# A change to a kernel

A Trainium2 kernel in Tile. Each change is traced through the code before it is run; then its result is given, and at the end why.

## The inputs

From the reference program:

~~~python
D_MODEL = 1024
BATCH = 1
SEQ = 256
DEPTH = 1
GRID_W = 64
CTX_LEN = 256
HEAD_DIM = 64
A_HEADS = 8
A_KV_HEADS = 2
A_GROUP = A_HEADS // A_KV_HEADS
WINDOW = 128
BLOCK = 128
A_SCALE = HEAD_DIM ** -0.5
MLA_HEADS = 8
MLA_NOPE = 64
MLA_ROPE = 32
MLA_V = 64
MLA_Q_LORA = 384
MLA_KV_LORA = 256
MLA_SCALE = (MLA_NOPE + MLA_ROPE) ** -0.5
A_Q_W = A_HEADS * HEAD_DIM
A_KV_W = A_KV_HEADS * HEAD_DIM
PROJ_SPLITS = (A_Q_W, A_Q_W + A_KV_W, A_Q_W + 2 * A_KV_W, A_Q_W + 2 * A_KV_W + MLA_Q_LORA,
               A_Q_W + 2 * A_KV_W + MLA_Q_LORA + MLA_KV_LORA)
PROJ_WIDTH = A_Q_W + 2 * A_KV_W + MLA_Q_LORA + MLA_KV_LORA + MLA_ROPE
MIX_WIDTH = A_HEADS * HEAD_DIM + MLA_HEADS * MLA_V
N_EXPERTS = 32
TOP_K = 4
D_FF = 1024
SWIGLU_LIMIT = 7.0
SWIGLU_ALPHA = 1.702
MOE_BLOCK = 256
ROPE_BASE = 10000.0
EPS = 1e-6
NEG_INF = -1e30
kernel_name = 'hybrid_swa_mla_moe_dit_layer'
_drawn_inputs = setup_inputs
def setup_inputs(seed: int = 0) -> dict:
    key = jax.random.key(seed)
    ks = jax.random.split(key, 24)
    f32 = jnp.float32
    L, D = DEPTH, D_MODEL
    def nrm(k, shape, scale):
        return jax.random.normal(k, shape, f32) * scale
    return {
        'x': nrm(ks[0], (BATCH, SEQ, D), 1.0),
        'c': nrm(ks[1], (BATCH, D), 1.0),
        'ctx': nrm(ks[2], (BATCH, CTX_LEN, D), 1.0),
        'c_ctx': nrm(ks[3], (D,), 1.0),
        'w_ada': nrm(ks[4], (L, D, 6 * D), 0.5 * D ** -0.5),
        'b_ada': nrm(ks[5], (L, 6 * D), 0.02),
        'g_mix_pre': 1.0 + nrm(ks[6], (L, D), 0.1),
        'g_mix_post': 1.0 + nrm(ks[7], (L, D), 0.1),
        'w_in': nrm(ks[8], (L, D, PROJ_WIDTH), D ** -0.5),
        'sink': nrm(ks[9], (L, A_HEADS), 1.0),
        'g_q_a': 1.0 + nrm(ks[10], (L, MLA_Q_LORA), 0.1),
        'w_uq': nrm(ks[11], (L, MLA_Q_LORA, MLA_HEADS * (MLA_NOPE + MLA_ROPE)), MLA_Q_LORA ** -0.5),
        'g_kv_a': 1.0 + nrm(ks[12], (L, MLA_KV_LORA), 0.1),
        'w_ukv': nrm(ks[13], (L, MLA_KV_LORA, MLA_HEADS * (MLA_NOPE + MLA_V)), MLA_KV_LORA ** -0.5),
        'w_o': nrm(ks[14], (L, MIX_WIDTH, D), MIX_WIDTH ** -0.5),
        'g_ffn_pre': 1.0 + nrm(ks[15], (L, D), 0.1),
        'g_ffn_post': 1.0 + nrm(ks[16], (L, D), 0.1),
        'w_router': nrm(ks[17], (L, D, N_EXPERTS), D ** -0.5),
        'b_router': nrm(ks[18], (L, N_EXPERTS), 0.01),
        'w_gate_up': nrm(ks[19], (L, N_EXPERTS, D, 2 * D_FF), D ** -0.5),
        'b_gate_up': nrm(ks[20], (L, N_EXPERTS, 2 * D_FF), 0.02),
        'w_down': nrm(ks[21], (L, N_EXPERTS, D_FF, D), D_FF ** -0.5),
        'b_down': nrm(ks[22], (L, N_EXPERTS, D), 0.02),
    }
def setup_inputs(seed=0):
    import zlib
    import numpy as np
    out = dict(_drawn_inputs(seed))
    spreads = {}
    factors = {'sink': 8.0, 'b_gate_up': 8.0, 'b_down': 8.0, 'g_q_a': 3.477, 'b_router': 4.927}
    for name, (base, spread) in spreads.items():
        noise = np.random.default_rng([zlib.crc32(name.encode()), seed]).standard_normal(out[name].shape)
        drawn = base * np.exp(spread * noise) if base else spread * noise
        out[name] = jnp.asarray(drawn.astype(out[name].dtype))
    for name, factor in factors.items():
        out[name] = (out[name] * factor).astype(out[name].dtype)
    return out
~~~

## The kernel

This version passes the check below. Parts that the changes do not touch are left out, as marked.

~~~python
from contextlib import ExitStack
import concourse.bass as bass
import concourse.tile as tile
from concourse import mybir
from concourse._compat import with_exitstack
F32 = mybir.dt.float32
F32R = mybir.dt.float32r
BF16 = mybir.dt.bfloat16
I32 = mybir.dt.int32
U32 = mybir.dt.uint32
AF = mybir.ActivationFunctionType
ALU = mybir.AluOpType
AX = mybir.AxisListType
PSUM = bass.MemoryType.PSUM
SP = mybir.EngineType.SP
P = 128
D = 1024
KD = D // P
T = 256
NT = T // P
E = 32
TOPK = 4
FF = 1024
CAP = 64
# ... lines 25 to 31 stand in the diff
LIMIT = 7.0
ALPHA = 1.702
A_SCALE = 64 ** -0.5
B_SCALE = 96 ** -0.5
NEG = -1e30
HEADS_A = [0, 4, 1, 5, 2, 6, 3, 7]
C_ID = 0
C_FOLD = C_ID + P
C_M0 = C_FOLD + CAP
C_M1 = C_M0 + P
C_TRI = C_M1 + P
C_IOTA = C_TRI + P
C_I96 = C_IOTA + P
C_E32 = C_I96 + 3 * E
C_THR = C_E32 + E
C_EV = C_THR + 1
C_ONE = C_EV + 1
C_END = C_ONE + P
R_CA, R_SA, R_CB, R_SB = 0, 64, 128, 160
R_SINK = 192
# ... lines 52 to 59 stand in the diff
W0, W1, W2, W3 = 16, 4, 16, 6
@with_exitstack
def layer_kernel(ctx, tc, x, cx, cc, wadr, bada, grows, win0, winB, winC, winD, wuqa, wuqb, wukv, wo, wr, wexp, bgu, bgx, bdn, cols, rows, consts, out):
    nc = tc.nc
    V, S, G, PE = nc.vector, nc.scalar, nc.gpsimd, nc.tensor
    cst = ctx.enter_context(tc.tile_pool(name="cst", bufs=1))
    ring = ctx.enter_context(tc.tile_pool(name="ring", bufs=R1))
    sm = ctx.enter_context(tc.tile_pool(name="sm", bufs=2))
    def slot():
        return ring.tile([P, 2048], F32, name="slot", tag="slot")
    def held(i):
        return cst.tile([P, 2048], F32, name="slot2", tag=f"held{i}")
    xt = [cst.tile([P, D], F32, name=f"xt{t}") for t in range(NT)]
    con = cst.tile([P, C_END], F32, name="con")
    col = cst.tile([P, G_END], F32, name="col")
    ccs = cst.tile([P, KD, 2], F32, name="ccs")
    posm = [cst.tile([P, E], F32, name=f"posm{t}") for t in range(NT)]
    wtok = [cst.tile([P, E], F32, name=f"wtok{t}") for t in range(NT)]
    vpost = cst.tile([P, D], F32, name="vpost")
    stM = ExitStack()
    stM.enter_context(tc.manual_schedule(engines={SP}))
    nc.sync.dma_start(ccs, cc)
    nc.sync.dma_start(con, consts)
    ident = con[:, C_ID:C_ID + P]
    fold = con[:, C_FOLD:C_FOLD + CAP]
    iota = con[:, C_IOTA:C_IOTA + P]
    mh = cst.tile([P, 8], F32, name="mh")
    G.memset(mh, -0.5)
    ident_b = cst.tile([P, P], BF16, name="ident_b")
    V.tensor_copy(ident_b, ident)
    tri_b = cst.tile([P, P], BF16, name="tri_b")
    V.tensor_copy(tri_b, con[:, C_TRI:C_TRI + P])
    ones_b = cst.tile([P, P], BF16, name="ones_b")
    V.memset(ones_b, 1.0)
    def rsqrt_mean(ss, n, r2=None):
        r = sm.tile([P, 1], F32, name="rstd", bufs=4)
        V.tensor_scalar(r, ss, 1.0 / n, EPS, op0=ALU.mult, op1=ALU.add)
        if r2 is None:
            r2 = sm.tile([P, 1], F32, name="rstd2", bufs=4)
        G.tensor_tensor(r2, r, mh[:, 0:1], op=ALU.pow)
        return r2
    flip = [0]
    def evac(o, i):
# ... lines 103 to 105 left out
        else:
            S.copy(o, i)
    def split(hi, lo, src, late=False, eng=V):
        a = S.copy(hi, src)
        b = eng.tensor_tensor(lo, src, hi.bitcast(F32), op=ALU.subtract)
# ... lines 111 to 113 left out
    def mm3(o, lhs, rhs, start, stop):
        lh, ll = lhs
        rh, rl = rhs
        PE.matmul(o, lh, rh, start=start, stop=False, skip_group_check=True)
        PE.matmul(o, lh, rl, start=False, stop=False, skip_group_check=True)
        PE.matmul(o, ll, rh, start=False, stop=stop, skip_group_check=True)
# ... lines 120 to 123 left out
    pqa = stA.enter_context(tc.tile_pool(name="pqa", bufs=1))
    stB = ExitStack()
    pq = stB.enter_context(tc.tile_pool(name="pq", bufs=1))
    stC = ExitStack()
    pc = stC.enter_context(tc.tile_pool(name="pc", bufs=1))
    stP = ExitStack()
    ps = stP.enter_context(tc.tile_pool(name="ps", bufs=1, space=PSUM))
    stQ = ExitStack()
    psb = stQ.enter_context(tc.tile_pool(name="psb", bufs=1, space=PSUM))
# ... lines 133 to 139 left out
    S.copy(onesr, con[:, C_ONE:C_ONE + P])
    mask_b = pqa.tile([P, 2 * P], BF16, name="mask_b")
    V.tensor_copy(mask_b, con[:, C_M0:C_M0 + 2 * P])
    row = pqa.tile([P, NT, R_END], F32, name="row")
# ... lines 144 to 149 left out
    ex = sm.tile([P, KD, 2], F32, name="ex", bufs=1)
    S.activation(ex, ccs, AF.Exp, scale=-1.0)
    V.tensor_scalar(ex, ex, 1.0, None, op0=ALU.add)
    V.reciprocal(ex, ex)
    silu = cst.tile([P, KD, 2], F32, name="silu")
    V.tensor_tensor(silu, ccs, ex, op=ALU.mult)
    silu4 = cst.tile([P, KD, 4], F32R, name="silu4")
    siluz = cst.tile([P, KD, 4], F32, name="siluz")
    V.memset(siluz, 0.0)
    V.tensor_copy(siluz[:, :, 0:2], silu)
    S.copy(silu4[:, :, 0:2], silu)
    V.tensor_tensor(silu4[:, :, 2:4], silu, silu4.bitcast(F32)[:, :, 0:2], op=ALU.subtract)
    mod = cst.tile([P, 2, KD, 2], F32, name="mod")
    st1 = ExitStack()
    p1 = st1.enter_context(tc.tile_pool(name="p1", bufs=1, side="right"))
    def load_ada(i):
        w = slot().rearrange("p (k c) -> p k c", c=D)
# ... lines 167 to 173 left out
    scr = slot().rearrange("p (j d) -> p j d", j=2)
    def norm_r(w, j, late=False):
        src = toks[w][j][0]
        ss = sm.tile([P, 1], F32, name="ss", bufs=4)
        a = S.activation(scr[:, j], src, AF.Square, accum_out=ss)
# ... lines 179 to 181 left out
    def norm_t(w, j, r):
        src = toks[w][j][0]
        xn = src if w == 0 else scr[:, j]
        V.tensor_scalar(xn, src, r, None, op0=ALU.mult)
        for g in range(2):
            p_ = ptp()
            for k in range(4):
                PE.transpose(p_[:, k], xn[:, (g * 4 + k) * P:(g * 4 + k + 1) * P], ident)
            S.copy(xraw[2 * w + g][:, :, j], p_)
    def fetch(src, n):
        w = slot()
        nc.sync.dma_start(w[:, 0:n], src)
        return w
    def units(tags):
        def load(src, n, use, late=False, eng=V, w=None):
            if w is None:
                w = fetch(src, n)
            m = n // len(use)
            r = []
            for i, q in enumerate(use):
                ei = eng[i] if isinstance(eng, tuple) else eng
                pool, bufs = tags[q]
                pr = pool.tile([P, 2, 1152], F32R, name="ws" + q, tag="ws" + q, bufs=bufs)
                pr = [pr[:, 0, 0:m], pr[:, 1, 0:m]]
                split(pr[0], pr[1], w[:, i * m:(i + 1) * m], late, ei)
                r.append(pr)
            return r
        return load
# ... lines 210 to 222 left out
    def ada_mm(ch, s, last):
# ... lines 224 to 231 left out
        for k in range(2):
            for q in range(2):
                for n in range(2):
                    PE.matmul(pad[ch][n], silu4[:, 2 * s + k], us[k][q][:, n * 512:(n + 1) * 512],
                              start=(s == 0 and k == 0 and q == 0), stop=(last and k == 1 and q == 1),
                              skip_group_check=True)
# ... lines 238 to 256 left out
    V.tensor_tensor(mod, pmt[:, :, :, 0:2], col[:, G_ADA:G_ADA + 16].rearrange("p (a k) -> p a k", a=2)[:, :, :, None]
                    .to_broadcast([P, 2, KD, 2]), op=ALU.add)
    V.tensor_tensor(mod, mod, pmt[:, :, :, 2:4], op=ALU.add)
    asc = cst.tile([P, KD, 2], F32, name="asc")
    V.scalar_tensor_tensor(asc, mod[:, 1], 1.0, col[:, G_MPRE:G_MPRE + 8][:, :, None].to_broadcast([P, KD, 2]),
                           op0=ALU.add, op1=ALU.mult)
    hTs = []
    def mod_x(w):
        which = toks[w][0][1]
        hi = cst.tile([P, KD, 2, P], F32R, name=f"hTh{w}", tag=f"big{w}")
        for k in range(KD):
            xf = xraw[2 * w + k // 4][:, k % 4]
            sc, bi = asc[:, k, which:which + 1], mod[:, 0, k, which:which + 1]
            V.tensor_scalar(xf, xf, sc, bi, op0=ALU.mult, op1=ALU.add)
            S.copy(hi[:, k], xf)
            (G if k % 4 == 3 else V).tensor_tensor(hTl[w][:, k], xf, hi.bitcast(F32)[:, k], op=ALU.subtract)
        hTs.append((hi, hTl[w]))
# ... lines 274 to 278 left out
    wB = kview(load1(winB[0], 1152, "a", True) + load1(winB[1], 1152, "b", True, G), 288)
# ... lines 280 to 284 left out
    kTg = [kv_[:, 0:512], kv_[:, 512:1024]]
    qTg = [x_.rearrange("p (t j c) -> p t j c", t=NT, c=P) for x_ in halves(1024, 2)]
    def proj(w, ws, n):
        p_ = [pmm((P, n)) for j in range(2)]
# ... lines 289 to 292 left out
    def rope(pool, o, i, cos, sin, h, nh):
        a = pool.tile([P, nh, 2, h], F32, name=f"ra{h}{nh}", tag=f"ra{h}", bufs=1)
        b = pool.tile([P, nh, 2, h], F32, name=f"rb{h}{nh}", tag=f"rb{h}", bufs=1)
        cb = cos.rearrange("p (a h) -> p a h", h=h)[:, None].to_broadcast([P, nh, 2, h])
        V.tensor_tensor(a, i, cb, op=ALU.mult)
        for j in range(2):
            sb = sin.rearrange("p (a h) -> p a h", h=h)[:, j][:, None].to_broadcast([P, nh, h])
            V.tensor_tensor(b[:, :, j], i[:, :, 1 - j], sb, op=ALU.mult)
        o = a if o is None else o
        V.tensor_tensor(o, a, b, op=ALU.add)
        return o
    def lowrank(p_, n, dst, sl, gcol):
        ss = sm.tile([P, 1], F32, name="ss", bufs=4)
        cn = pc.tile([P, 384], F32, name="cn")
        S.activation(cn[:, 0:n], p_, AF.Square, accum_out=ss)
        r = rsqrt_mean(ss, n)
        V.tensor_scalar(cn[:, 0:n], p_, r, None, op0=ALU.mult)
        m = n // P
        pt = ptp((P, m, P))
        for k in range(m):
            PE.transpose(pt[:, k], cn[:, k * P:(k + 1) * P], ident)
        for k in range(m):
            g = col[:, gcol + k:gcol + k + 1]
            if dst is cqT:
                S.activation(dst[:, sl, k], pt[:, k], AF.Copy, scale=g)
                continue
            S.activation(dst[0][:, sl, k], pt[:, k], AF.Copy, scale=g)
            V.scalar_tensor_tensor(dst[1][:, sl, k], pt[:, k], g, dst[0].bitcast(F32)[:, sl, k], op0=ALU.mult,
                                   op1=ALU.subtract)
    def stage_b(i, p_):
        t = i - 2
        pv = p_[:, 128:256].rearrange("p (h d) -> p h d", h=2)
        S.copy(vg[:, i], pv)
        kag = pc.tile([P, 2, 2, 32], F32, name="kag")
        kin = p_[:, 0:128].rearrange("p (h a d) -> p h a d", h=2, a=2)
        if t >= 0:
            rope(pc, kag, kin, row[:, t, R_CA:R_CA + 64], row[:, t, R_SA:R_SA + 64], 32, 2)
            rope(sm, krt[:, i].rearrange("p (h a d) -> p h a d", h=1, a=2),
# ... lines 331 to 336 left out
        PE.transpose(pt, kag.rearrange("p h a d -> p (h a d)"), ident)
        split(kTg[0][:, i * P:(i + 1) * P], kTg[1][:, i * P:(i + 1) * P], pt)
    def stage_a(t, p_):
# ... lines 340 to 343 left out
        for j in range(4):
            PE.transpose(pt[:, j], qf[:, j * P:(j + 1) * P], ident)
        split(qTg[0][:, t], qTg[1][:, t], pt)
    ones_f = con[:, C_ONE:C_ONE + P]
    ada_n = [0]
    ada_q = []
    def ada_load(pool=None):
        ch, s = divmod(ada_n[0], 4)
        ada_n[0] += 1
        if s == 0:
            G.memset(accs[ch], 0.0)
            nc.sync.dma_start(accs[ch][0:1], bada[ch:ch + 1])
        w = slot() if pool is None else pool.tile([P, 2048], F32, name="ax", tag="ax", bufs=1)
        w = w.rearrange("p (k c) -> p k c", c=D)
        nc.sync.dma_start(w, wadr[8 + ch * 4 + s].rearrange("p (k c) -> p k c", c=D))
        ada_q.append((ch, s, w))
    def ada_do(n=1):
        for _ in range(n):
            ch, s, w = ada_q.pop(0)
            a = accs[ch]
            for k in range(2):
                sk = silu[:, 2 * s + k, 0:1]
                if (ch, s, k) in ADA_G:
                    S.activation(w[:, k], w[:, k], AF.Copy, scale=sk)
                    G.tensor_tensor(a, a, w[:, k], op=ALU.add)
                else:
                    V.scalar_tensor_tensor(a, w[:, k], sk, a, op0=ALU.mult, op1=ALU.add)
# ... lines 371 to 375 left out
        for j, p_ in enumerate(proj(w, wC, 256)):
# ... lines 377 to 386 left out
        for j, p_ in enumerate(proj(w, wB, 288)):
# ... lines 388 to 392 left out
    pA = proj(1, wA, 512)
    ada_do()
    ada_load(p1)
    pD = proj(1, wD, 384)
    ada_do()
    for j in range(2):
        stage_a(j, pA[j])
    for j in range(2):
        lowrank(pD[j], 384, cqT, j, G_QA)
    ws = kview(load1(None, 1024, "a", w=fkv), 512)
    def up(i, p_, ws):
        for k in range(2):
            mm3(p_, (ckvT[0][:, i, k], ckvT[1][:, i, k]), ws[k], k == 0, k == 1)
        return p_
    pk = [up(i, prow() if i < 2 else pmm(), ws) for i in range(4)]
    st1.close()
    stC.close()
    st2 = ExitStack()
    p2 = ctx.enter_context(tc.tile_pool(name="p2", bufs=1, side="right", reuse_waits="tile"))
    kTm = [[cst.tile([P, 4, 4 * P], F32R, name=f"kTm{i}", tag=f"big{i}") for i in range(2)],
           [p2.tile([P, 4, 4 * P], F32R, name=f"kTl{i}", tag=f"k{i}") for i in range(2)]]
    qTm = [p2.tile([P, 2, NT, 4, P], F32R, name=f"qTm{i}", tag=f"q{i}") for i in range(2)]
    av = st2.enter_context(tc.tile_pool(name="av", bufs=1, side="right", reuse_waits="tile"))
# ... lines 416 to 423 stand in the diff
        S.copy(k96[:, :, 0:64], pk[i].rearrange("p (h d) -> p h d", h=8))
        for g in range(2):
            pt = ptp((96, 4, P))
            for j in range(4):
                PE.transpose(pt[:, j], k96[:, g * 4 + j], ident)
            ks = slice(i * P, (i + 1) * P)
            split(kTm[0][g][0:96, :, ks], kTm[1][g][0:96, :, ks], pt)
    wq = [fuq[0][:, 0:768], fuq[0][:, 768:1536], fuq[1][:, 0:768]]
    q96 = {}
    def q_up(n, t):
        if n == 0:
            q96[t] = pqa.tile([P, 8, 96], F32, name="q96", tag="ct", bufs=2)
        pq_ = prow((P, 4, 96))
        for k in range(3):
            PE.matmul(pq_, cqT[:, t, k], wq[k][:, n * 384:(n + 1) * 384], start=(k == 0), stop=(k == 2))
        S.copy(q96[t][:, n * 4:n * 4 + 4, 0:64], pq_[:, :, 0:64])
        rope(sm, q96[t][:, n * 4:n * 4 + 4, 64:96].rearrange("p h (a d) -> p h a d", a=2),
             pq_[:, :, 64:96].rearrange("p h (a d) -> p h a d", a=2), row[:, t, R_CB:R_CB + 32],
             row[:, t, R_SB:R_SB + 32], 16, 4)
        pt = ptp((96, 4, P))
        for j in range(4):
            PE.transpose(pt[:, j], q96[t][:, n * 4 + j], ident)
        split(qTm[n][0:96, 0, t], qTm[n][0:96, 1, t], pt)
    wv = []
    def v_split():
        r = slot().bitcast(F32R)
        split(r[:, 0:1024], r[:, 1024:2048], fuq[1][:, 768:1792])
        wv.extend([[r[:, k * 512:(k + 1) * 512], r[:, 1024 + k * 512:1536 + k * 512]] for k in range(2)])
    def v_up(i):
        pv = up(i, prow(), wv).rearrange("p (h d) -> p h d", h=8)
        S.copy(vm[:, i], pv)
    y = []
    def open_y():
        stQ.close()
        psy = stP.enter_context(tc.tile_pool(name="psy", bufs=1, space=PSUM, reuse_waits="tile"))
# ... lines 459 to 461 left out
    def load_wo(i):
        w = slot()
        nc.sync.dma_start(w, wo[i])
        for k in range(2):
            wov[2 * i + k] = w[:, k * 1024:(k + 1) * 1024]
    vmix = accs[0]
    rb = cst.tile([P, E], F32, name="rb")
    vcol = cst.tile([P, 2, KD], F32, name="vcol")
    wrb = accs[1][:, 0:KD * E].rearrange("p (k e) -> p k e", e=E)
    gs_ = {}
    def spread0(ch):
        gs_[ch] = slot()
        S.dma_start(gs_[ch][:, 0:D], bass.AP(tensor=grows.tensor, offset=grows.offset + (0 if ch == 0 else 1) * D,
                                             ap=[[0, P], [1, D]]))
    def spread1(ch):
        a, gs = accs[ch], gs_[ch]
        for n in range(2):
            sl = slice(n * 512, (n + 1) * 512)
            p_ = pmm((P, 512))
            PE.matmul(p_, ones_f, a[:, sl], start=True, stop=True)
            V.tensor_tensor(a[:, sl], p_, gs[:, sl], op=ALU.mult)
    def column(ch):
        p_ = pmm((P, KD))
        for k in range(KD):
            PE.matmul(p_[:, k:k + 1], accs[ch][:, k * P:(k + 1) * P], ones_f[:, 0:1], start=(k == 0), stop=(k == KD - 1),
                      skip_group_check=True)
        o = vcol[:, ch - 1]
        if ch == 1:
            V.tensor_copy(o, p_)
            V.tensor_tensor(wrb, wrs, o[:, :, None].to_broadcast([P, KD, E]), op=ALU.mult)
            p_ = pmm((P, E))
            for k in range(KD):
                PE.matmul(p_, ones_f, wrb[:, k], start=(k == 0), stop=(k == KD - 1))
            V.tensor_tensor(rb, p_, row[:, 0, R_BR:R_BR + E], op=ALU.add)
        else:
# ... lines 497 to 546 stand in the diff
                kt = 2 * g + kk
                ks = slice(kt * P, (kt + 1) * P)
                ops = []
                for h in range(2):
# ... lines 551 to 562 stand in the diff
                        PE.matmul(st[h][:, kk], *ops[h][i], start=(kk == 0 and i == 0), stop=(i == 3 and not (a and g)),
# ... lines 564 to 576 stand in the diff
        for kt in range(4):
# ... lines 578 to 592 stand in the diff
    def mix(k):
        for t in range(NT):
# ... lines 595 to 600 stand in the diff
                ada_load()
            if ada_q:
# ... lines 603 to 639 stand in the diff
        mix(u - 2)
        if u < 6:
            load_wo(u - 2)
# ... lines 643 to 650 stand in the diff
    if MANX:
        stM.close()
        stM.enter_context(tc.manual_schedule(engines={SP, *[getattr(mybir.EngineType, e_) for e_ in MANX]}))
    mix(KD - 1)
# ... lines 655 to 674 stand in the diff
    nx = stN.enter_context(tc.tile_pool(name="nx", bufs=2, reuse_waits="tile"))
    masks = []
    hs = [slice(n * 512, (n + 1) * 512) for n in range(2)]
    yv = [pqa.tile([P, D], F32, name="yv", tag="ct", bufs=2) for t in range(NT)]
    hT = [[nx.tile([P, 4, P], F32, name=f"h2T{n}") for n in range(2)] for t in range(NT)]
    sq = nx.tile([P, 512], F32, name="sq")
    r2 = [cst.tile([P, 1], F32, name=f"r2{t}") for t in range(NT)]
    wtr = [cst.tile([P, E], F32, name=f"wtr{t}") for t in range(NT)]
    def sums(src, n, o=None):
        s1 = sm.tile([P, 1], F32, name="ss", bufs=4)
        V.tensor_tensor(s1, src[:, 0:1], src[:, 1:2], op=ALU.add)
        return rsqrt_mean(s1, n, o)
    ssy = [sm.tile([P, 2], F32, name="ssy") for t in range(NT)]
    ssx = [sm.tile([P, 2], F32, name="ssx") for t in range(NT)]
    rs, pls = {}, {}
    trs = {}
    def ysq(t, n):
        S.activation(sq, y[t][n], AF.Square, accum_out=ssy[t][:, n:n + 1])
    def ymul(t, n):
        V.tensor_tensor(yv[t][:, hs[n]], y[t][n], vmix[:, hs[n]], op=ALU.mult)
    def xa(t, n):
        V.scalar_tensor_tensor(xt[t][:, hs[n]], yv[t][:, hs[n]], rs[t], xt[t][:, hs[n]], op0=ALU.mult, op1=ALU.add)
        S.activation(sq, xt[t][:, hs[n]], AF.Square, accum_out=ssx[t][:, n:n + 1])
    def xb(t, n):
        p_ = pmm((P, 4, P))
        for k in range(4):
            PE.transpose(p_[:, k], xt[t][:, (n * 4 + k) * P:(n * 4 + k + 1) * P], ident)
        S.copy(hT[t][n], p_)
# ... lines 703 to 708 left out
    def top(t):
        lg = sm.tile([P, E], F32, name="lg")
        V.scalar_tensor_tensor(lg, pls[t], r2[t], rb, op0=ALU.mult, op1=ALU.add)
        v8 = sm.tile([P, 8], F32, name="v8")
        V.max(v8, lg)
        i8 = sm.tile([P, 8], U32, name="i8")
        V.max_index(i8, v8, lg)
        f8 = sm.tile([P, TOPK], F32, name="f8")
        V.tensor_copy(f8, i8[:, 0:TOPK])
        eq = sm.tile([P, TOPK, E], F32, name="eq")
        V.tensor_tensor(eq, con[:, C_E32:C_E32 + E][:, None].to_broadcast([P, TOPK, E]),
                        f8[:, :, None].to_broadcast([P, TOPK, E]), op=ALU.is_equal)
        mk = sm.tile([P, E], BF16, name="mk")
        V.tensor_reduce(mk, eq.rearrange("p j e -> p e j"), axis=AX.X, op=ALU.max)
        masks.append(mk)
# ... lines 724 to 728 left out
        PE.matmul(pp, tri_b, masks[t], start=(t == 0), stop=True)
        tk["p", t] = pp
    def pos(t):
        pp = tk["p", t]
        V.scalar_tensor_tensor(posm[t], pp, 1.0, masks[t], op0=ALU.add, op1=ALU.mult)
        V.tensor_scalar(posm[t], posm[t], -1.0, None, op0=ALU.add)
    def weigh(t):
        v8, eq = tk[t]
        nv = sm.tile([P, 1], F32, name="nv")
        V.tensor_scalar(nv, v8[:, 0:1], -1.0, None, op0=ALU.mult)
        w4 = sm.tile([P, TOPK], F32, name="w4")
        sw = sm.tile([P, 1], F32, name="sw")
        S.activation(w4, v8[:, 0:TOPK], AF.Exp, bias=nv, accum_out=sw)
        V.reciprocal(sw, sw)
        V.tensor_scalar(w4, w4, sw, None, op0=ALU.mult)
        V.tensor_tensor(eq, eq, w4[:, :, None].to_broadcast([P, TOPK, E]), op=ALU.mult)
        V.tensor_reduce(wtok[t], eq.rearrange("p j e -> p e j"), axis=AX.X, op=ALU.add)
        ri = sm.tile([P, 1], F32, name="ri")
        V.reciprocal(ri, r2[t])
        V.tensor_scalar(wtr[t], wtok[t], ri, None, op0=ALU.mult)
# ... lines 749 to 752 left out
    oh0 = [sm.tile([P, 2, CAP], F32, name=f"oh{t}", bufs=1) for t in range(NT)]
    def hot(t):
        for i in range(2):
            V.tensor_scalar(oh0[t][:, i], iota[:, 0:CAP], posm[t][:, i:i + 1], r2[t], op0=ALU.is_equal, op1=ALU.mult)
    def warm(n):
        p_ = pmm((P, 2 * P))
        for i in range(n):
            PE.matmul(p_, ident_b, mask_b, start=True, stop=True)
    for f in XSEQ:
        eval(f)
    stN.close()
    stA.close()
    stP.close()
    mo = ctx.enter_context(tc.tile_pool(name="mo", bufs=2, reuse_waits="tile"))
    pacc = ctx.enter_context(tc.tile_pool(name="pacc", bufs=1, space=PSUM, reuse_waits="tile"))
    pm = ctx.enter_context(tc.tile_pool(name="pm", bufs=2, space=PSUM, reuse_waits="tile"))
    acc = [[pacc.tile([P, 512], F32, name=f"acc{t}{n}") for n in range(2)] for t in range(NT)]
    bg = mo.tile([P, E, 2, 4, 2], F32, name="bg", bufs=1)
    S.dma_start(bg, bgu)
    def px_tile():
        return pm.tile([P, 4, P], F32, name="px", tag="px", bufs=1)
    class Gather:
        def __init__(self, cols_, eng, oh=None):
            self.cols, self.eng, self.ne = cols_, eng, len(cols_)
            if oh is None:
                oh = [mo.tile([P, 2, CAP], F32, name="oh", tag=f"oh{t}") for t in range(NT)]
                for i, (pos_ap, w_ap) in enumerate(cols_):
                    for t in range(NT):
                        eng.tensor_scalar(oh[t][:, i], iota[:, 0:CAP], pos_ap(t), r2[t], op0=ALU.is_equal, op1=ALU.mult)
# ... lines 782 to 784 left out
        def pick(self, px, g):
            ne = self.ne
            for k in range(4):
                kk = g * 4 + k
                for t in range(NT):
                    PE.matmul(px[:, k, 0:ne * CAP], xt[t][:, kk * P:(kk + 1) * P],
                              self.oh[t][:, 0:ne].rearrange("p e c -> p (e c)"),
                              start=(k == 0 and t == 0), stop=(t == NT - 1), skip_group_check=True)
        def keep(self, px, g, spread=False):
            ne = self.ne
            for k in range(4):
                kk = g * 4 + k
                o, i = self.x[:, kk, 0:ne].rearrange("p e c -> p (e c)"), px[:, k, 0:ne * CAP]
                if spread and k % 2:
                    V.tensor_scalar(o, i, vcol[:, 1, kk:kk + 1], vcol[:, 0, kk:kk + 1], op0=ALU.mult, op1=ALU.add)
                else:
                    S.activation(o, i, AF.Identity, scale=vcol[:, 1, kk:kk + 1], bias=vcol[:, 0, kk:kk + 1])
# ... lines 802 to 805 left out
        def place(self, i):
            ctt = mo.tile([P, NT, P], F32, name="ctt", tag=f"ctt{i}")
            px = px_tile()
            for t in range(NT):
                wo_ = mo.tile([P, 2, CAP], F32, name="wo_", tag=f"wo{t}", bufs=1)
                self.eng.tensor_scalar(wo_, self.oh[t][:, i][:, None].to_broadcast([P, 2, CAP]),
                                       self.cols[i][1](t), None, op0=ALU.mult)
                PE.transpose(px[:, t], wo_.rearrange("p a c -> p (a c)"), ident)
            S.copy(ctt, px[:, 0:NT])
            self.ctt.append(ctt)
    def gemm(pt, wk, lhs, ks, after=None):
        for k in ks:
            for h in range(2):
                PE.matmul(pt[HALF[h]], lhs(k), wk(k, h), start=(k == 0), stop=(k == KD - 1), skip_group_check=True)
    def pw_tile():
        return pm.tile([P, 512], F32, name="pw", tag="pw", bufs=2)
    def evict(pt, name):
        y = mo.tile([P, 512], F32, name=name, tag="gy", bufs=GYB)
        S.copy(y, pt)
        return y
    def flip_z(gu):
        pf = pm.tile([P, 4, 2, CAP], F32, name="pf", tag="pf", bufs=1)
        for b in range(4):
            PE.transpose(pf[:, b].rearrange("p h c -> p (h c)"), gu[:, b * P:(b + 1) * P], ident)
        return pf
    def swiglu(pf, bias, actT, c):
# ... lines 832 to 834 left out
        V.tensor_scalar(zg, zg, LIMIT, None, op0=ALU.min)
        sg = mo.tile([P, 4, CAP], F32, name="sg")
        S.activation(sg, zg, AF.Sigmoid, scale=ALPHA)
        V.tensor_scalar(zl, zl, LIMIT, -LIMIT, op0=ALU.min, op1=ALU.max)
        V.tensor_tensor(sg, zg, sg, op=ALU.mult)
# ... lines 840 to 849 left out
    def pre(p, eng=G, oh=None):
        es = (2 * p, 2 * p + 1)
# ... lines 852 to 874 left out
    NL = 3 * E
    flag = cst.tile([P, 1], F32, name="flag")
    cnt = cst.tile([1, 1], I32, name="cnt")
    def count():
        mk3 = []
        for t in range(NT):
            mk3.append(mo.tile([P, 3, E], BF16, name="mk3", tag="z"))
# ... lines 882 to 888 left out
        PE.matmul(px[0:1, 1:2], flag[0:NL], con[0:NL, C_ONE:C_ONE + 1], start=True, stop=True,
                  skip_group_check=True)
# ... lines 891 to 915 left out
    def loads(n):
        for q in order[:n]:
            if q not in slots:
                load(q[0], (q[1],))
# ... lines 920 to 960 left out
    def finish():
        ssy = [sm.tile([P, 2], F32, name="ssy") for t in range(NT)]
        f = [slot() for t in range(NT)]
        for t in range(NT):
            for n in range(2):
                S.activation(f[t][:, D + n * 512:D + n * 512 + 512], acc[t][n], AF.Square, accum_out=ssy[t][:, n:n + 1])
                V.tensor_tensor(f[t][:, hs[n]], acc[t][n], vpost[:, hs[n]], op=ALU.mult)
        for t in range(NT):
            r = sums(ssy[t], D)
            for n in range(2):
                V.scalar_tensor_tensor(f[t][:, hs[n]], f[t][:, hs[n]], r, xt[t][:, hs[n]], op0=ALU.mult, op1=ALU.add)
                nc.sync.dma_start(out[0, t * P:(t + 1) * P, hs[n]], f[t][:, hs[n]])
    finish()
    stM.close()
    n_over = nc.values_load(cnt[0:1, 0:1], min_val=0, max_val=NL)
    with tc.If(n_over > 0):
        ov = slot()
        px = px_tile().rearrange("p k c -> p (k c)")
        PE.matmul(px[0:NL, 0:1], con[0:NL, C_TRI:C_TRI + NL], flag[0:NL], start=True, stop=True)
        sel = ov[:, 0:NL]
        before = ov[:, NL:NL + 1]
        V.tensor_copy(before[0:NL], px[0:NL, 0:1])
        V.tensor_scalar(sel[0:NL], con[0:NL, C_I96:C_I96 + NL], before[0:NL], flag[0:NL], op0=ALU.is_equal, op1=ALU.mult)
        px = px_tile().rearrange("p k c -> p (k c)")
        PE.matmul(px[0:1, 0:NL], con[0:NL, C_EV:C_EV + 1], sel[0:NL], start=True, stop=True)
# ... lines 986 to 988 left out
        for t in range(NT):
            pair = []
            for i, src in enumerate((posm[t], wtr[t])):
                rep = ov[:, 256:256 + NL].rearrange("p (a e) -> p a e", e=E)
                V.tensor_copy(rep, src[:, None].to_broadcast([P, 3, E]))
                px = px_tile().rearrange("p k c -> p (k c)")
                PE.transpose(px[0:NL, 0:P], rep.rearrange("p a e -> p (a e)"), ident)
# ... lines 996 to 1001 left out
                PE.matmul(px[:, 0:NL], tr[0:NL], sel[0:NL], start=True, stop=True)
                tab = ov[:, 512 + (2 * t + i) * NL:512 + (2 * t + i + 1) * NL]
                V.tensor_copy(tab, px[:, 0:NL])
                pair.append(tab)
            tabs.append(pair)
        with tc.For_i(0, n_over, 1) as i:
            ei = nc.values_load(lst[0:1, bass.ds(i, 1)], engines=[SP], min_val=0, max_val=E - 1)
            bt = ov[:, 896:912].rearrange("p (c b h) -> p c b h", c=2, b=4)
            nc.sync.dma_start(bt, bgx[bass.ds(ei, 1)].rearrange("o p c b h -> p (o c) b h"))
            def dyn(s0):
                ws_ = {}
                def wk(k, h):
                    j = s0 + k // 2
                    if j not in ws_:
                        ws_[j] = slot()
                        nc.sync.dma_start(ws_[j], wexp[bass.ds(ei * SLOTS + j, 1)].rearrange("o p c -> p (o c)"))
# ... lines 1018 to 1033 left out
def _layout(i):
    import numpy as np
    g = {k: np.asarray(v) for k, v in i.items()}
    f = np.float32
    w = {}
    w["x"] = g["x"].reshape(NT, P, D)
    w["cx"] = g["ctx"].reshape(NT, P, D)
    w["cc"] = np.stack([g["c"].reshape(KD, P), g["c_ctx"].reshape(KD, P)], -1).transpose(1, 0, 2)
    wa = g["w_ada"].reshape(KD, P, 6 * D)
    w["wadr"] = wa.reshape(4, 2, P, 6, D).transpose(3, 0, 2, 1, 4).reshape(24, P, 2048)
    w["bada"] = g["b_ada"].reshape(6, D)[2:6]
    w["grows"] = np.concatenate([g[n].reshape(1, D) for n in ("g_mix_post", "g_ffn_post")])
    win = g["w_in"].reshape(KD, P, -1)
    qa = win[:, :, 0:512].reshape(KD, P, 8, 64)[:, :, HEADS_A].reshape(2, 4, P, 512)
    w["win0"] = qa.transpose(0, 2, 1, 3).reshape(2, P, 2048)
    kb = np.concatenate([win[:, :, 512:768], win[:, :, 1408:1440]], 2).reshape(2, 4, P, 288)
    w["winB"] = kb.transpose(0, 2, 1, 3).reshape(2, P, 1152)
    w["winC"] = win[:, :, 1152:1408].transpose(1, 0, 2).reshape(P, 2048)
    w["winD"] = win[:, :, 768:1152].reshape(2, 4, P, 384).transpose(0, 2, 1, 3).reshape(2, P, 1536)
    uq = g["w_uq"].reshape(3, P, 768)
    w["wuqa"] = uq[0:2].transpose(1, 0, 2).reshape(P, 1536)
    kv = g["w_ukv"].reshape(256, 8, 2, 64).transpose(0, 2, 1, 3).reshape(2, P, 1024)
    kv = kv.reshape(2, P, 2, 512).transpose(1, 2, 0, 3).reshape(P, 2048)
    w["wukv"] = kv[:, 0:1024]
    w["wuqb"] = np.concatenate([uq[2], kv[:, 1024:2048]], 1)
    o_ = g["w_o"].reshape(16, 64, D)[HEADS_A + list(range(8, 16))]
    w["wo"] = o_.reshape(4, 2, P, D).transpose(0, 2, 1, 3).reshape(4, P, 2048)
    w["wr"] = g["w_router"].reshape(KD, P, E).transpose(1, 0, 2)
    wexp = np.empty((E, SLOTS, P, 2, 2, 512), f)
    gu = g["w_gate_up"].reshape(E, 4, 2, P, 2, 2, 512)
    wexp[:, 0:8].reshape(E, 2, 4, P, 2, 2, 512)[...] = gu.transpose(0, 5, 1, 3, 2, 4, 6)
    dn = g["w_down"].reshape(E, 4, 2, P, 2, 512)
    wexp[:, 8:12][...] = dn.transpose(0, 1, 3, 2, 4, 5)
    w["wexp"] = wexp.reshape(E * SLOTS, P, 2048)
    b = g["b_gate_up"].reshape(E, 2, 2, 4, P).transpose(0, 4, 2, 3, 1)
# ... lines 1069 to 1077 stand in the diff
        inv = f(10000.0) ** (-np.arange(q, dtype=f) / f(q))
        ang = np.concatenate([(pos // 64).astype(f)[:, None] * inv, (pos % 64).astype(f)[:, None] * inv], 1)
        c, s = np.cos(ang).astype(f), np.sin(ang).astype(f)
        return [c, c, -s, s]
    rows = np.concatenate(table(64) + table(32)
                          + [np.broadcast_to(g["sink"].reshape(1, 8), (T, 8)),
                             np.broadcast_to(g["b_router"].reshape(1, E), (T, E))], 1)
    w["rows"] = rows.reshape(NT, P, R_END).transpose(1, 0, 2)
    con = np.zeros((P, C_END), f)
    r = np.arange(P)
    con[:, C_ID:C_ID + P] = np.eye(P)
    con[:, C_FOLD:C_FOLD + CAP] = (r[:, None] % CAP == np.arange(CAP)[None])
    con[:, C_M0:C_M0 + P] = np.where(r[None] <= r[:, None], 0.0, NEG)
    con[:, C_M1:C_M1 + P] = np.where(r[None] >= r[:, None], 0.0, NEG)
    con[:, C_TRI:C_TRI + P] = r[:, None] < r[None]
    con[:, C_IOTA:C_IOTA + P] = r[None] % CAP
    con[:, C_I96:C_I96 + 3 * E] = np.arange(3 * E)[None]
    con[:, C_E32:C_E32 + E] = np.arange(E)[None]
    con[:, C_THR] = (r // E + 1) * CAP
    con[:, C_EV] = r % E
    con[:, C_ONE:C_ONE + P] = 1.0
    w["consts"] = con
    return {k: np.ascontiguousarray(v, f) for k, v in w.items()}
_TC = {"schedule_with_timeline_sim": True}
_ORDER = ["x", "cx", "cc", "wadr", "bada", "grows", "win0", "winB", "winC", "winD", "wuqa", "wuqb", "wukv", "wo", "wr", "wexp", "bgu", "bgx", "bdn", "cols",
          "rows", "consts"]
def kernel(**inputs):
# ... lines 1105 to 1109 left out
    for n in _ORDER:
        arrays[f"in_{n}"] = w[n]
        args.append(nc.dram_tensor(f"in_{n}", w[n].shape, F32, kind="ExternalInput").ap())
    args.append(nc.dram_tensor("out_0", (1, T, D), F32, kind="ExternalOutput").ap())
# ... lines 1114 to 1117 left out
~~~

## The check

Each version is built for the chip and then run in the instruction-level simulator with its race detector on. The run must end, and the outputs must be finite and agree with the reference within bounds. A version can fail by a data race, a semaphore race, a deadlock, NaN or inf, wrong values, a read of memory that it has not written, or a refusal by the build. The simulator fills memory that was never written with NaN and refuses most reads of bytes that still belong to an earlier tile. Tile gives a tile its slot at its first write; tiles of one tag take their slots in the order in which the code first writes them, while other ready work may be reordered; a deadlock over slots is found when the kernel is built.

## Change 1, to the kernel above

~~~diff
--- before.py
+++ after.py
@@ -25,7 +25,7 @@
 SLOTS = 12
 R1 = 5
 R2 = 4
-RSEQ = ("r", "r", "d0", "d1", "r", "r", "d2", "k0", "q0", "b0", "k1", "q1", "b1", "r", "x", "x", "x", "x")
+RSEQ = ("d0", "d1", "d2", "r", "r", "r", "k0", "q0", "b0", "k1", "q1", "b1", "r", "r", "x", "x", "x", "x")
 ADA_G = {(c, s, k) for c in (1, 2) for s in range(4) for k in range(1)}
 ADA_N = {0, 4, 2, 3, 7}
 EPS = 1e-6
@@ -52,8 +52,8 @@
 R_BR = 200
 R_END = 232
 G_ADA, G_MPRE, G_QA, G_KVA, G_FPRE, G_SINK = 0, 48, 56, 59, 61, 69
-G_END = 70
-OFB = 4
+G_END = 71
+OFB = 3
 GYB = 3
 MANX = ('PE', 'DVE', 'Activation', 'Pool')
 XSEQ = ("ysq(0,0)", "ymul(0,0)", "ysq(0,1)", "norm1(0)", "ymul(0,1)", "ysq(1,0)", "ymul(1,0)", "ysq(1,1)", "warm(W0)", "xa(0,0)", "xb(0,0)", "norm1(1)", "ymul(1,1)", "xa(0,1)", "warm(W1)", "xb(0,1)", "logit(0,0)", "xa(1,0)", "norm2(0)", "xb(1,0)", "logit(0,1)", "xa(1,1)", "warm(W1)", "xb(1,1)", "logit(1,0)", "logit(1,1)", "top(0)", "norm2(1)", "place(0)", "warm(W2)", "top(1)", "place(1)", "warm(W3)", "pos(0)", "hot(0)", "pos(1)", "hot(1)")
@@ -416,8 +416,21 @@
     vm = av.tile([P, 4, 8, 64], F32, name="vm")
     nsink = sm.tile([P, 8], F32, name="nsink", bufs=1)
     V.tensor_scalar(nsink, row[:, 0, R_SINK:R_SINK + 8], -1.0 / A_SCALE, None, op0=ALU.mult)
-    sel = av.tile([8, 8, P], F32R, name="sel")
-    S.copy(sel, ident[0:8, 0:8][:, :, None].to_broadcast([8, 8, P]))
+    sel = av.tile([P, 4, P], F32R, name="sel")
+    for h in range(2):
+        hp = slice(64 * h, 64 * h + 64)
+        S.copy(sel[hp], ident[hp, 64 * h:64 * h + 4][:, :, None].to_broadcast([64, 4, P]))
+    mxs = {}
+    def clear(g):
+        mxs[g] = av.tile([P, NT, P], F32, name="mx", tag="mx", bufs=2)
+        G.memset(mxs[g], 0.0)
+    clear("a")
+    clear(0)
+    mask_s = av.tile([P, NT, 2, P], BF16, name="mask_s")
+    for h in range(2):
+        for c in range(2):
+            V.tensor_copy(mask_s[64 * h:64 * h + 64, :, c],
+                          mask_b[64 * c:64 * c + 64].rearrange("p (t k) -> p t k", t=NT))
     def k_up(i):
         k96 = pqa.tile([P, 8, 96], F32, name="k96", tag="ct", bufs=2)
         S.copy(k96[:, :, 64:96], krt[:, i][:, None].to_broadcast([P, 8, 32]))
@@ -497,50 +510,48 @@
             V.scalar_tensor_tensor(o, p_, 1.0, col[:, G_FPRE:G_FPRE + KD], op0=ALU.add, op1=ALU.mult)
             V.tensor_tensor(wrs, wrs, o[:, :, None].to_broadcast([P, KD, E]), op=ALU.mult)
     HALF = [slice(0, CAP), slice(CAP, P)]
-    mxs = {}
     rows_ = {}
     ess = {}
     def top_a(j):
-        if j == 0:
-            mxs["a"] = sm.tile([P, NT, 8], F32, name="mxa", bufs=1)
         for t in range(NT):
             s_ = [pmm((P, 512)) for h in range(2)]
-            for h in range(2):
-                PE.matmul(s_[h], qTg[0][HALF[h], t, j], kTg[0][HALF[h]], start=True, stop=False, skip_group_check=True)
             kb = 3 - t
             for h in range(2):
-                PE.matmul(s_[h][:, kb * P:(kb + 1) * P], ident_b, mask_b[:, t * P:(t + 1) * P], start=False, stop=True,
+                PE.matmul(s_[h][:, kb * P:(kb + 1) * P], ident_b, mask_b[:, t * P:(t + 1) * P], start=True, stop=False,
                           skip_group_check=True)
             for h in range(2):
-                V.tensor_reduce(mxs["a"][:, t, 4 * h + j:4 * h + j + 1], s_[h], axis=AX.X, op=ALU.max)
+                PE.matmul(s_[h], qTg[0][HALF[h], t, j], kTg[0][HALF[h]], start=False, stop=True, skip_group_check=True)
+            for h in range(2):
+                V.tensor_reduce(mxs["a"][:, t, 64 * h + j:64 * h + j + 1], s_[h], axis=AX.X, op=ALU.max)
     def top_b(h):
         n, j = divmod(h, 4)
-        if j == 0:
-            mxs[n] = sm.tile([P, NT, 4], F32, name=f"mxb{n}", bufs=1)
         for t in range(NT):
             s_ = pmm((P, 512))
             PE.matmul(s_, qTm[n][0:96, 0, t, j], kTm[0][n][0:96, j], start=True, stop=True)
             V.tensor_reduce(mxs[n][:, t, j:j + 1], s_, axis=AX.X, op=ALU.max)
     def shift(g):
-        m, n = mxs[g], 8 if g == "a" else 4
+        m = mxs[g]
         if g == "a":
-            V.scalar_tensor_tensor(m, m, -1.0, nsink[:, None].to_broadcast([P, NT, 8]), op0=ALU.mult, op1=ALU.min)
+            m4 = m.rearrange("p t (h c) -> p t h c", h=2)[:, :, :, 0:4]
+            V.scalar_tensor_tensor(m4, m4, -1.0, nsink.rearrange("p (h j) -> p h j", h=2)[:, None].to_broadcast([P, NT, 2, 4]),
+                                   op0=ALU.mult, op1=ALU.min)
         else:
-            V.tensor_scalar(m, m, -1.0, None, op0=ALU.mult)
+            V.tensor_scalar(m[:, :, 0:4], m[:, :, 0:4], -1.0, None, op0=ALU.mult)
         p_ = pmm((P, T))
         for t in range(NT):
-            PE.transpose(p_[0:n, t * P:(t + 1) * P], m[:, t], ident)
-        r = rows_[g] = av.tile([8, T], F32R, name="nmax", tag="nmax", bufs=2)
-        S.copy(r[0:n], p_[0:n])
+            PE.transpose(p_[:, t * P:(t + 1) * P], m[:, t], ident)
+        r = rows_[g] = av.tile([P, T], F32R, name="nmax", tag="nmax", bufs=2)
+        S.copy(r, p_)
         if g == "a":
-            ess[g] = av.tile([8, T], F32, name="es", bufs=1)
-            S.activation(ess[g], r.bitcast(F32), AF.Exp, scale=A_SCALE, bias=col[0:8, G_SINK:G_SINK + 1])
+            for h in range(2):
+                ess[h] = av.tile([P, T], F32, name=f"es{h}")
+                S.activation(ess[h], r.bitcast(F32), AF.Exp, scale=A_SCALE, bias=col[:, G_SINK + h:G_SINK + h + 1])
     pT_ = {}
     pa_ = {}
     def weights(u):
         a = u < 4
         pT_[u] = [av.tile([P, 4, T], F32, name="pT", bufs=4) for h in range(2)]
-        pa_[u] = [av.tile([P, 2, T], F32, name="pa", bufs=2) for h in range(2)]
+        pa_[u] = [av.tile([P, 2, T], F32, name="pa", bufs=3) for h in range(2)]
         for g in range(2):
             st = [pmm((P, 2, T)) for h in range(2)]
             for kk in range(2):
@@ -551,12 +562,12 @@
                     if a:
                         k_ = [x_[HALF[h], ks] for x_ in kTg]
                         q_ = [x_[HALF[h], :, u] for x_ in qTg]
-                        sl, r = sel[:, 4 * h + u], rows_["a"]
+                        sl, r = sel[HALF[h], u], rows_["a"][HALF[h]]
                     else:
                         n, j = divmod(2 * (u - 4) + h, 4)
                         k_ = [x_[n][0:96, j, ks] for x_ in kTm]
                         q_ = [qTm[n][0:96, i, :, j] for i in range(2)]
-                        sl, r = sel[0:4, j], rows_[n][0:4]
+                        sl, r = sel[0:96, j], rows_[n][0:96]
                     ops.append([(k_[0], q_[0]), (k_[0], q_[1]), (k_[1], q_[0]), (sl, r)])
                 for i in range(4):
                     for h in range(2):
@@ -564,13 +575,16 @@
                                   skip_group_check=True)
                 if a and g:
                     t = 3 - kt
-                    for h in range(2):
-                        PE.matmul(st[h][:, kk, t * P:(t + 1) * P], mask_b[:, t * P:(t + 1) * P], ident_b, start=False,
-                                  stop=True, skip_group_check=True)
+                    for c in range(2):
+                        for h in range(2):
+                            PE.matmul(st[h][:, kk, t * P + c * 64:t * P + c * 64 + 64], mask_s[HALF[h], t, c],
+                                      ident_b[HALF[h], HALF[h]], start=False, stop=True, skip_group_check=True)
             for h in range(2):
                 S.activation(pT_[u][h][:, 2 * g:2 * g + 2], st[h], AF.Exp, scale=A_SCALE if a else B_SCALE)
         for h in range(2):
-            G.tensor_tensor(pa_[u][h], pT_[u][h][:, 0:2], pT_[u][h][:, 2:4], op=ALU.add)
+            eng, pa = (V if h else G), pa_[u][h]
+            eng.tensor_tensor(pa, pT_[u][h][:, 0:2], pT_[u][h][:, 2:4], op=ALU.add)
+            eng.tensor_tensor(pa[:, 0], pa[:, 0], pa[:, 1], op=ALU.add)
     def values(u):
         pT, pa = pT_.pop(u), pa_.pop(u)
         po = pmm((P, 2, T))
@@ -578,15 +592,13 @@
             for h in range(2):
                 vs = vg[:, kt, h] if u < 4 else vm[:, kt, 2 * (u - 4) + h]
                 PE.matmul(po[HALF[h], 0], vs, pT[h][:, kt], start=(kt == 0), stop=(kt == 3), skip_group_check=True)
-        for i in range(2):
-            for h in range(2):
-                PE.matmul(po[HALF[h], 1], ones_f[:, 0:64], pa[h][:, i], start=False, stop=(i == 1 and u >= 4),
-                          skip_group_check=True)
+        for h in range(2):
+            PE.matmul(po[HALF[h], 1], ones_f[:, 0:64], pa[h][:, 0], start=False, stop=(u >= 4), skip_group_check=True)
         if u < 4:
             for h in range(2):
-                PE.matmul(po[HALF[h], 1], sel.bitcast(F32)[:, 4 * h + u, 0:64], ess["a"], start=False, stop=True,
+                PE.matmul(po[HALF[h], 1], sel.bitcast(F32)[:, u, 0:64], ess[h], start=False, stop=True,
                           skip_group_check=True)
-        rz = av.tile([P, T], F32, name="rz", bufs=2)
+        rz = av.tile([P, T], F32, name="rz", bufs=1)
         V.reciprocal(rz, po[:, 1])
         oT[u] = av.tile([P, T], F32, name="of", bufs=OFB)
         V.tensor_tensor(oT[u], po[:, 0], rz, op=ALU.mult)
@@ -595,6 +607,20 @@
             for n in range(2):
                 PE.matmul(y[t][n], oT[k][:, t * P:(t + 1) * P], wov[k][:, n * 512:(n + 1) * 512],
                           start=(k == 0), stop=(k == KD - 1), skip_group_check=True)
+    rings2 = []
+    slots = {}
+    tag = {"b0": "big0", "b1": "big1", "d0": "held0", "d1": "held1", "d2": "held2"}
+    def load(e, js):
+        for j in js:
+            q = RSEQ[len(slots) % len(RSEQ)]
+            if q == "r":
+                w = slot()
+            elif q == "x":
+                w = rings2[0].tile([P, 2048], F32, name="slot2", tag="slot2")
+            else:
+                w = (cst if q in tag else p2).tile([P, 2048], F32, name="slot2", tag=tag.get(q, q))
+            slots[e, j] = w
+            nc.sync.dma_start(w, wexp[e * SLOTS + j])
     def ada(n):
         for _ in range(n):
             if ada_n[0] < 16:
@@ -603,37 +629,51 @@
                 ada_do()
     ada_load()
     ada_load()
-    for i in range(4):
-        top_a(i)
-        k_up(i)
-        ada(1)
+    stM.close()
+    stM.enter_context(tc.manual_schedule(engines={SP, mybir.EngineType.PE}))
+    k_up(0)
+    top_a(0)
+    k_up(1)
+    top_a(1)
+    ada(1)
+    k_up(2)
+    k_up(3)
+    top_a(2)
+    top_a(3)
+    v_split()
+    ada(2)
+    for t in range(NT):
+        q_up(0, t)
+    for i in range(2):
+        v_up(i)
     shift("a")
-    for n in range(2):
-        for t in range(NT):
-            q_up(n, t)
-        if n == 0:
-            v_split()
-            ada(1)
-    for i in range(4):
+    clear(1)
+    for t in range(NT):
+        q_up(1, t)
+    for i in range(2, 4):
         v_up(i)
     open_y()
-    spread0(0)
+    ada(1)
     load_wo(0)
     for j in range(4):
         weights(j)
+        if j:
+            values(j - 1)
         top_b(2 * j)
         top_b(2 * j + 1)
+        if j > 1:
+            mix(j - 2)
         if j % 2:
             shift(j // 2)
-        if j:
-            values(j - 1)
-        if j > 1:
-            mix(j - 2)
         if j == 0:
+            load_wo(1)
+            spread0(0)
+        if j == 1:
+            column(1)
             spread1(0)
-            load_wo(1)
-            column(1)
         ada(2)
+        if j == 3:
+            load(0, range(0, 3))
     for u in range(4, 8):
         weights(u)
         values(u - 1)
@@ -643,8 +683,10 @@
         if u == 4:
             column(2)
             ada(2)
+        if u == 5:
+            load(0, range(3, 6))
+        if u == 6:
             spread0(3)
-        if u == 6:
             spread1(3)
     values(7)
     mix(6)
@@ -655,20 +697,8 @@
     st2.close()
     stB.close()
     ring2 = ctx.enter_context(tc.tile_pool(name="ring2", bufs=R2, side="right", reuse_waits="tile"))
-    slots = {}
-    tag = {"b0": "big0", "b1": "big1", "d0": "held0", "d1": "held1", "d2": "held2"}
-    def load(e, js):
-        for j in js:
-            q = RSEQ[len(slots) % len(RSEQ)]
-            if q == "r":
-                w = slot()
-            elif q == "x":
-                w = ring2.tile([P, 2048], F32, name="slot2", tag="slot2")
-            else:
-                w = (cst if q in tag else p2).tile([P, 2048], F32, name="slot2", tag=tag.get(q, q))
-            slots[e, j] = w
-            nc.sync.dma_start(w, wexp[e * SLOTS + j])
-    load(0, range(0, 8))
+    rings2.append(ring2)
+    load(0, range(6, 8))
     load(1, range(0, 4))
     load(0, range(8, 12))
     stN = ExitStack()
@@ -1069,9 +1099,11 @@
     w["bgu"] = b.transpose(1, 0, 2, 3, 4)
     w["bgx"] = b
     w["bdn"] = g["b_down"].reshape(E, D)
+    sk = np.full((P, 2), NEG, f)
+    sk[0:4, 0], sk[64:68, 1] = g["sink"].reshape(2, 4)
     w["cols"] = np.concatenate(
         [g[n].reshape(-1, P).T for n in ("b_ada", "g_mix_pre", "g_q_a", "g_kv_a", "g_ffn_pre")]
-        + [np.tile(g["sink"].reshape(8, 1), (P // 8, 1))], 1)
+        + [sk], 1)
     pos = np.arange(T)
     def table(dim):
         q = dim // 4
~~~

### Trace

1. The hunks, in order.
- `RSEQ` reordered: d0,d1,d2,r,r,r,k0,q0,...
- `G_END` 71; `OFB` 3.
- `sel` becomes [P,4,P] F32R; new `mx` tiles (tag "mx", bufs 2) cleared by `clear`; new `mask_s` BF16.
- `top_a` issues the mask matmul first; `shift` transposes the full [P,P]; `nmax` is [P,T]; `es0`, `es1`.
- `weights`: `pa` bufs 3; `sel`/`rows_` sliced by HALF or 0:96; mask matmuls with K=64 into `st[h]`; `pa` folded.
- `values`: one sum matmul, `ess[h]`, `rz` bufs 1.
- `load` moved up; PE put under manual schedule; attention loop reordered; `load(0,0..5)` earlier.
- Host: two sink columns, filled with NEG elsewhere.

2. `sel`. For p in 0..63, `sel[p,j,:] = ident[p,j]`, so 1 where p==j. For p in 64..127, `ident[p,64+j]`, so 1 where p==64+j. All 128 partitions are written. `sel[HALF[h],u]` picks row 64h+u of `rows_["a"]`. `sel[0:96,j]` picks rows j and 64+j.

3. Does row 64+j pollute the MLA shift? `clear(g)` zeroes `mx`, and `top_b` writes only columns 0:4. After the transpose, rows 64..67 of `rows_[n]` are 0. The sum is row j alone. `G.memset(mxs[g], 0.0)` closes this.

4. Slots of tag "mx", bufs 2. The first writes are "a", 0, then 1. `clear(1)` needs the slot of "a", whose last reader is the transpose in `shift("a")`, written one line earlier. On GpSimd nothing that `shift("a")` needs stands behind that memset: the ADA_G adds before it are independent. `top_b(4)` writes `mxs[1]` at j=2, after the clear.

5. `top_a` accumulation. The mask matmul has start=True on columns kb·128 of a full 512-column bank (t=0: 384..511; t=1: 256..383). The Trainium skill page "PSUM — Partial Sum Buffer" states that a first matmul clears the written-bits of the whole bank on the quadrants it writes, and that a later one adds where a bit is set and overwrites where it is clear. The output covers 128 partitions. The score matmul therefore adds onto the mask block and overwrites the other 384 columns. Each `s_[h]` is its own tile.

6. `shift("a")`. `m4` covers columns 64h+0..3, matching `64*h+j`. `nsink` viewed (h j) gives head 4h+j, and HEADS_A puts head j+4h in half h of block j. The operand of the `scalar_tensor_tensor` has three free dims (t,h,c), with a step-0 broadcast; the printed `asc` line uses fewer, and `tensor_tensor` in `rope` uses three. Whether this instruction accepts three the Trainium skill does not say; this stays an open build risk.

7. `ess[h]`. Bias column h holds sink[4h+j] at partition 64h+j and NEG elsewhere. Other rows give exp(x·0.125 − 1e30) = 0, which is finite. The live rows give exp(sink − A_SCALE·max) with an argument ≤ 0, through the `min` with `nsink`. In `values`, `sel[:,u,0:64]` sums rows u and 64+u of `ess[h]`; one of them is 0. The result is the sink term of head 4h+u. `G_SINK`+1 = 70 < `G_END` = 71, and the host columns count 48+8+3+2+8+2 = 71.

8. `mask_s[64h+r,t,c,k] = mask_b[64c+r, t·128+k]`. The matmul with `ident_b[HALF[h],HALF[h]]` gives out[k,n] = mask_b[64c+n, t·128+k], landing at column t·128+c·64+n. This equals the old product. Both operands start at partition 64h. The copies shift partitions 0↔64 with one SBUF input, so the two-input quadrant hazard does not apply.

9. Row tiles within one bank of `st[h]`. That PSUM page warns that different row tiles must not write one bank together. For a: k/q, `sel` and mask matmuls into `st[h]` all use rows HALF[h], so there is one row tile per bank. For MLA all four use 0:96. In `top_a`, `s_[1]` gets a K=128 matmul at row 0, then a K=64 matmul at row 64. Both occupy rows 64..127 of the array and are of different tiling modes. The old code had this pair in the other order; the measured collision is for tiles of one mode. This is a small residual risk.

10. `pa` fold. `pa[:,0] += pa[:,1]` yields the sum of four key blocks. `po[HALF,1]` has start=False. The kt=0 matmul with start=True cleared the bank for those quadrants, so this matmul overwrites, and the sink matmul then adds. With bufs 3: `weights(0)` takes two slots and `weights(1)` h=0 the third. h=1 waits for `pa_[0][0]`, which is read by the PE in `values(0)`. That call follows `weights(1)`, but its matmuls need `pT_[0]`, `pa_[0]`, `ess` and a pmm tile, beside `vg`, `ones_f` and `sel`, which are written earlier. The pmm tile is freed by the Exp activations, not by the waiting add. No cycle forms.

11. `pT` bufs 4: `weights(j+1)` needs the slots of j−1, released by `values(j−1)`, which is issued in trip j. `oT` bufs 3: at j=3, `values(2)` makes oT[1], oT[2] live, then `mix(1)`. At u=4, `values(3)` then `mix(2)`. At the end, `values(7)` runs with oT[6], oT[7] live. The peak is 2. `rz` is read by the next V line.

12. Order of names. `weights(4)` needs `rows_[0]` (`shift(0)`, j=1). `weights(6)` needs `rows_[1]` (`shift(1)`, j=3). With `nmax` bufs 2, `shift(1)` takes the slot of "a", last read in `weights(3)` earlier in that trip. `top_b(0)` follows all `k_up` and `q_up`.

13. Ada counts. Two loads come first, then ada(1)+ada(2)+ada(1)+ada(2) = 6 rounds before `column(1)`, against 4+1 = 5 in the old code. `column(2)` follows 12 rounds, old 13. The last is ada(2) at u=4, giving 14, old 15. Chunks loaded in the left-out lines 371 to 392 decide whether 14 suffices. If two were loaded there and done (the printed `ada_load(p1)` is one), then `ada_n` = 4 after the two loads, and round r finishes chunk r+1. Chunk 7 is done at r=6, chunk 11 at r=10, chunk 15 at r=14. That fits `column(1)` and `spread1(3)` exactly. It also explains the move of `column(1)` to j=1. The base count is not printed.

14. Ring, R1=5, SP in program order. After j=3: wo[1] is live until `mix(3)`, plus up to two ada slots. At u=4, `load_wo(2)` makes four; ada(2) then drains the ada slots. At u=5, `mix(3)` frees wo[1], and `load_wo(3)` leaves wo2, wo3. The three "r" loads make 5. At u=6, `mix(4)` comes and then `spread0(3)` needs a slot. wo2 is read by `mix(5)`, which is issued at u=7, after the PE matmul of `spread1(3)`.

15. Is that a cycle? The `spread1` matmul n=0 needs no `gs`. Its V multiply waits for the `gs` DMA, which needs a slot, which needs `mix(5)` on the PE. V and Activation are not manually ordered here, so `values(6)` and the Exps may pass them. The two pmm tiles of `spread1` stay held until the multiply. In fixed PE order, `weights(7)` needs two more pmm tiles at once, and then `po`. If pmm has 4 buffers (8 banks less 4 for y), then `st` g=0 takes two. In rotation g=1 and `po` need free slots, and these come back after each Exp. The pmm buffer count is left out. Step 14 also assumes that no `held`/ring tile from left-out lines remains.

16. Early loads into held0..2 wait on the prior tiles of those tags, whose definitions are partly left out. SBUF growth is about 2 KiB for `mx`, 1 KiB for `mask_s` and 1 KiB for `es`, with `sel` down 2 KiB; `pa` +2, `rz` −1, `of` −1. The total cannot be formed.

17. Weighing. No printed line gives a certain fault. Possible ones, in rank: a slot deadlock at `spread0(3)` with a full ring (step 15), a build refusal for space or operand shape (steps 6, 16), and the ada count (step 13). The riskiest new access is `sel[0:96,j]` against `rows_[n][0:96]`, closed by `G.memset(mxs[g], 0.0)`. The forecast is a pass, with moderate confidence.

Verdict before the run: it passes the check (chance of passing: 60 in 100).

### Result

The version passed the check. It also gave the right result on a Trainium2 chip.

## Why change 1 passed

A near version failed with a data race:

~~~text
PsumBankConflict: PSUM bank conflict (core 0): PE WRITE(mm_1298) and the earlier PE WRITE(mm_1298) both use PSUM bank 2, partitions 0-31, and nothing orders them: the earlier instruction is PE instruction #588 and engine PE is only synchronized with PE instructions through #548. PSUM collision: two Tensor Engine matmuls from different row tiles (stationary operands at SBUF partitions 64 and 0, tiling mode 64x128) write the same PSUM bank quadrant (partitions 0-127 and 0-127) without ordering. The PE array runs different row tiles of one tiling mode concurrently; on trn2 this is NRT error 1004 (PSUM_COLLISION) at 4 or more fp32 columns per matmul and silently wrong sums at 1-2 columns.
[cut]
~~~

From that version to this one:

~~~diff
--- before.py
+++ after.py
@@ -421,7 +421,15 @@
         hp = slice(64 * h, 64 * h + 64)
         S.copy(sel[hp], ident[hp, 64 * h:64 * h + 4][:, :, None].to_broadcast([64, 4, P]))
-    mxs = {g: av.tile([P, NT, P], F32, name=f"mx{g}") for g in ("a", 0, 1)}
-    for g in mxs:
+    mxs = {}
+    def clear(g):
+        mxs[g] = av.tile([P, NT, P], F32, name="mx", tag="mx", bufs=2)
         G.memset(mxs[g], 0.0)
+    clear("a")
+    clear(0)
+    mask_s = av.tile([P, NT, 2, P], BF16, name="mask_s")
+    for h in range(2):
+        for c in range(2):
+            V.tensor_copy(mask_s[64 * h:64 * h + 64, :, c],
+                          mask_b[64 * c:64 * c + 64].rearrange("p (t k) -> p t k", t=NT))
     def k_up(i):
         k96 = pqa.tile([P, 8, 96], F32, name="k96", tag="ct", bufs=2)
@@ -569,8 +577,7 @@
                     t = 3 - kt
                     for c in range(2):
-                        cs = HALF[c]
                         for h in range(2):
-                            PE.matmul(st[h][:, kk, t * P + c * 64:t * P + c * 64 + 64], mask_b[cs, t * P:(t + 1) * P],
-                                      ident_b[cs, cs], start=False, stop=True, skip_group_check=True)
+                            PE.matmul(st[h][:, kk, t * P + c * 64:t * P + c * 64 + 64], mask_s[HALF[h], t, c],
+                                      ident_b[HALF[h], HALF[h]], start=False, stop=True, skip_group_check=True)
             for h in range(2):
                 S.activation(pT_[u][h][:, 2 * g:2 * g + 2], st[h], AF.Exp, scale=A_SCALE if a else B_SCALE)
@@ -641,4 +648,5 @@
         v_up(i)
     shift("a")
+    clear(1)
     for t in range(NT):
         q_up(1, t)
~~~

The weakest place was the mask matmul in `weights`, now split into K=64 pieces that accumulate into `st[h]`. The rule comes from the Trainium skill page "PSUM — Partial Sum Buffer", and the message agrees with it: two matmuls from different row tiles of one tiling mode must not write one bank quadrant unordered, and PE program order does not separate them.

The near version used `mask_b[cs, ...]` and `ident_b[cs, cs]` with `cs = HALF[c]`. The row tile followed `c`, while the bank followed `h`. Each `st[h]` therefore took c=0 from partition 0 and c=1 from partition 64. The message names mm_1298 twice, with stationary operands at partitions 64 and 0 in mode 64x128. It does not say which pair. The c=0 and c=1 pieces of one `st[h]` fit, and so do the `sel` matmul at partition 64 and the c=0 piece at partition 0, both into `st[1]`. Either way two row tiles write one bank. The c=0 and c=1 pieces have disjoint 64-column ranges, but they share the bank.

This version copies both halves of `mask_b` into each partition half of `mask_s`, then issues `mask_s[HALF[h], t, c]` with `ident_b[HALF[h], HALF[h]]`. The k/q, `sel[HALF[h], u]` and mask matmuls into `st[h]` all start at partition 64h, so each bank sees one row tile.

The kernel before the change used one matmul over all 128 rows of `mask_b`, which is not a 64x128 tile; that is likely what protected it. The near version on a chip: not run.

The trace in hindsight. One guess proves false, in step 13: that two chunks were done before the counted rounds. The old kernel passed with 5 rounds before `column(1)`, which needs chunks 0 to 7, so at least three were done by then. The counts do not fit exactly, and they do not explain the move of `column(1)`. Step 9 decided it: "one row tile per bank" is the property the near version lacked, and step 8 checked the layout of `mask_s`. Step 17 named `sel[0:96,j]` as riskiest; the near run points to the mask matmul instead.

Steps 13, 15 and 16 rested on left-out lines or a guess: the starting ada count, the number of `pmm` buffers, and the definitions of the tiles in held0..2 with the SBUF total. The result settles them: 14 ada rounds sufficed, the full ring at `spread0(3)` formed no deadlock, and the space fitted. The build accepted the operand of step 6, and the mixed-mode pair in `top_a` raised no conflict.

To carry over. When a matmul is split into K=64 pieces, list the start partition of the stationary operand for every matmul that writes each PSUM tile. Matmuls of one tiling mode into one bank quadrant must share a row tile or be ordered; disjoint columns do not separate them.
